# A change to a kernel

A Trainium2 kernel in Tile. Each change is traced through the code before it is run; then its result is given, and at the end why.

## The inputs

From the reference program:

~~~python
D_MODEL = 1024
BATCH = 1
SEQ = 256
DEPTH = 1
DEC_BATCH = 1
DEC_SEQ = 1024
PAST_LEN = 256
GRID_W = 64
MIX_WIDTH = D_MODEL
CONV_WIDTH = MIX_WIDTH // 2
SSD_WIDTH = MIX_WIDTH - CONV_WIDTH
SSD_HEAD_DIM = 64
SSD_HEADS = SSD_WIDTH // SSD_HEAD_DIM
SSD_GROUPS = 2
HEADS_PER_GROUP = SSD_HEADS // SSD_GROUPS
D_STATE = 128
CHUNK = 128
KSIZE = 3
D_FF = 2816
N_MOD = 6
EPS = 1e-6
SSD_CONV_CH = SSD_WIDTH + 2 * SSD_GROUPS * D_STATE
D_IN_PROJ = 3 * CONV_WIDTH + 2 * SSD_WIDTH + 2 * SSD_GROUPS * D_STATE + 2 * SSD_HEADS
kernel_name = "hybrid_shortconv_ssd_convffn_diffusion_step"
_drawn_inputs = setup_inputs
def setup_inputs(seed: int = 0) -> dict:
    key = jax.random.key(seed)
    ks = jax.random.split(key, 32)
    f32 = jnp.float32
    nrm = lambda k, shp, s: jax.random.normal(k, shp, f32) * s
    dt0 = jnp.exp(jax.random.uniform(ks[14], (DEPTH, 2, SSD_HEADS), f32, np.log(1e-3), np.log(1e-1)))
    return {
        "x_prompt": nrm(ks[0], (BATCH, SEQ, D_MODEL), 1.0),
        "x_sample": nrm(ks[1], (DEC_BATCH, DEC_SEQ, D_MODEL), 1.0),
        "state_ssd_fwd": nrm(ks[2], (DEC_BATCH, DEPTH, SSD_HEADS, SSD_HEAD_DIM, D_STATE), 0.5),
        "state_ssd_bwd": nrm(ks[3], (DEC_BATCH, DEPTH, SSD_HEADS, SSD_HEAD_DIM, D_STATE), 0.5),
        "c": nrm(ks[4], (DEC_BATCH, D_MODEL), 1.0),
        "c_ctx": nrm(ks[5], (D_MODEL,), 1.0),
        "g_norm1": 1.0 + nrm(ks[6], (DEPTH, D_MODEL), 0.02),
        "g_norm2": 1.0 + nrm(ks[7], (DEPTH, D_MODEL), 0.02),
        "w_ada": nrm(ks[8], (DEPTH, D_MODEL, N_MOD * D_MODEL), 0.5 * D_MODEL ** -0.5),
        "b_ada": nrm(ks[9], (DEPTH, N_MOD * D_MODEL), 0.02),
        "w_in": nrm(ks[10], (DEPTH, D_MODEL, D_IN_PROJ), D_MODEL ** -0.5),
        "w_conv_short": nrm(ks[11], (DEPTH, KSIZE, CONV_WIDTH), KSIZE ** -0.5),
        "w_conv_ssd": nrm(ks[12], (DEPTH, KSIZE, SSD_CONV_CH), KSIZE ** -0.5),
        "b_conv_ssd": nrm(ks[13], (DEPTH, SSD_CONV_CH), 0.02),
        "dt_bias": jnp.log(jnp.expm1(dt0)),
        "a_log": jnp.log(jax.random.uniform(ks[15], (DEPTH, 2, SSD_HEADS), f32, 1.0, 16.0)),
        "d_skip": 1.0 + nrm(ks[16], (DEPTH, SSD_HEADS), 0.1),
        "g_ssd_norm": 1.0 + nrm(ks[17], (DEPTH, SSD_WIDTH), 0.02),
        "w_out": nrm(ks[18], (DEPTH, MIX_WIDTH, D_MODEL), MIX_WIDTH ** -0.5),
        "w_up": nrm(ks[19], (DEPTH, D_MODEL, 2 * D_FF), D_MODEL ** -0.5),
        "w_ffn_conv": nrm(ks[20], (DEPTH, KSIZE, KSIZE, 2 * D_FF), KSIZE ** -1.0),
        "b_ffn_conv": nrm(ks[21], (DEPTH, 2 * D_FF), 0.02),
        "w_down": nrm(ks[22], (DEPTH, D_FF, D_MODEL), D_FF ** -0.5),
        "g_final": 1.0 + nrm(ks[23], (D_MODEL,), 0.02),
    }
def setup_inputs(seed=0):
    import zlib
    import numpy as np
    out = dict(_drawn_inputs(seed))
    spreads = {}
    factors = {'g_norm2': 8.0, 'd_skip': 3.871, 'g_ssd_norm': 8.0, 'b_ffn_conv': 8.0, 'g_final': 2.9}
    for name, (base, spread) in spreads.items():
        noise = np.random.default_rng([zlib.crc32(name.encode()), seed]).standard_normal(out[name].shape)
        drawn = base * np.exp(spread * noise) if base else spread * noise
        out[name] = __import__('jax').numpy.asarray(drawn.astype(out[name].dtype))
    for name, factor in factors.items():
        out[name] = (out[name] * factor).astype(out[name].dtype)
    return out
~~~

## The kernel

This version passes the check below. Parts that the changes do not touch are left out, as marked.

~~~python
import numpy as np
import concourse.bass as bass
import concourse.tile as tile
from concourse import mybir
F32 = mybir.dt.float32
F32R = mybir.dt.float32r
AF = mybir.ActivationFunctionType
ALU = mybir.AluOpType
PSUM = bass.MemoryType.PSUM
DRAM = bass.MemoryType.DRAM
P = 128
D = 1024
KT = D // P
TP, TS = 256, 1024
TT = TP + TS
L = 128
NH = 8
HD = 64
N_IN = 24
# ... lines 20 to 29 stand in the diff
_SM = [("g1", 8), ("g2", 8), ("gf", 8), ("wcs", 12), ("wcx", 24), ("bcx", 8), ("dsk", 4),
       ("gsd", 4), ("wff", 44 * 9), ("bff", 44), ("bada", 48), ("cc", 16)]
def _sm_offsets():
    out, o = {}, 0
    for n, w in _SM:
# ... lines 35 to 37 left out
SMO, SMW = _sm_offsets()
class Norm:
    pass
def body(nc, tc, A):
    cnt = [0]
    def T(pool, shape, tag, bufs, dt=F32):
# ... lines 44 to 49 stand in the diff
        g.__exit__(None, None, None)
    act = nc.scalar.activation
    V = nc.vector
    dma = nc.sync.dma_start
    def tt(out, a, b, op, eng=None):
        (eng or V).tensor_tensor(out=out, in0=a, in1=b, op=op)
    def stt(out, a, s, b, op0, op1):
        V.scalar_tensor_tensor(out=out, in0=a, scalar=s, in1=b, op0=op0, op1=op1)
    def ts(out, a, s1, s2, op0, op1):
        V.tensor_scalar(out=out, in0=a, scalar1=s1, scalar2=s2, op0=op0, op1=op1)
    g_dr, dr = open_pool("dr", space=DRAM)
    g_con, con = open_pool("con")
    g_wst, wst = open_pool("wst")
    sm = T(con, [P, SMW], "sm", 1)
    wff0, wff1 = SMO["wff"]
    dma(sm[:, wff1:], A["sm"][:, wff1:])
    dma(sm[:, 0:wff0], A["sm"][:, 0:wff0])
    def smv(n):
        a, b = SMO[n]
        return sm[:, a:b]
# ... lines 70 to 75 left out
    ones = T(con, [P, P], "ones", 1)
    V.memset(ones, 1.0)
    epsc = T(con, [P, 1], "epsc", 1)
    V.memset(epsc, EPS)
    arow = T(con, [40, 1], "arow", 1)
    act(arow, rows[:, 0:1], AF.Exp)
    ts(arow, arow, -1.0, None, ALU.mult, ALU.bypass)
    sc = T(con, [P, KT, 32], "sc", 1)
    V.memset(sc, 0.0)
# ... lines 85 to 93 stand in the diff
    def pacc():
        return T(ps, [P, 1024], "acc", 2)
    def pst():
        return T(ps, [P, 512], "yp", 1)
    def psa():
        return T(ps, [P, 512], "sa", 3)
    def wload(src, lo_eng, raw=None):
        if raw is None:
            raw = T(wst, [P, KT, P], "raw", 2)
        dma(raw, src)
        hi = T(wst, [P, KT, P], "whi", 3, F32R)
        act(hi, raw, AF.Copy)
# ... lines 106 to 120 stand in the diff
        pt = [psa(), psa()]
        for k in range(KT):
            w = wt()
            dma(w, A["w_ada"][k * P:(k + 1) * P, (cc - 2) * 1024:(cc - 1) * 1024])
            q = 32 * (k % 4)
            for i in range(2):
                nc.tensor.matmul(pt[i][q:q + 32, :], sc[:, k, :], w[:, i * 512:(i + 1) * 512],
                                 start=k < 4, stop=k >= 4, skip_group_check=True,
                                 tile_position=(0, q))
        for i in range(2):
            s = T(cv, [P, 1024], "cv", 4)
            act(s[:, 0:512], pt[i], AF.Copy)
            tp = psa()
            for b in range(4):
                nc.tensor.transpose(tp[:, b * P:(b + 1) * P], s[:, b * P:(b + 1) * P], ident)
            b0 = cc * 8 + i * 4
            V.tensor_reduce(out=mod[:, b0:b0 + 4, :],
                            in_=tp.rearrange("p (b g v) -> p b v g", b=4, g=4)[:, :, 0:2, :],
                            axis=mybir.AxisListType.X, op=ALU.add)
            tt(mod[:, b0:b0 + 4, :], mod[:, b0:b0 + 4, :],
               smv("bada")[:, b0:b0 + 4].unsqueeze(2).broadcast_to([P, 4, 2]), ALU.add)
# ... lines 142 to 144 left out
    def col(blk, k, v):
        return mod[:, blk * 8 + k, v:v + 1]
    def after(a, b):
        tc.add_manual_dep(a.ins, b.ins.name, mybir.DependencyInfo(
            mybir.DependencyClass.NoSync, mybir.DependencyReason.DATA), reason="table order")
    def lnexp_table(prev):
        t = nc.scalar.preload_act_table_set("natural_log_exp_and_others")
        after(t, prev)
        return t
    def rstd(out, acc_ap, n, psf, width, prev, behind=None):
        tab = lnexp_table(prev)
        for a in range(0, n, 512):
            b = min(n, a + 512)
            pp = psf()
            mm = nc.tensor.matmul(pp[:, 0:b - a], ones, acc_ap[:, a:b], start=True, stop=True)
            if behind is not None:
                after(mm, behind)
            ln = act(out[:, a:b], pp[:, 0:b - a], AF.Ln, scale=1.0 / width, bias=epsc)
            after(ln, tab)
        return act(out, out, AF.Exp, scale=-0.5)
    xT = A["xT"]
# ... lines 166 to 177 left out
    xs = [T(nrm, [P, TS], "x", 8) for _ in range(KT)]
    pr_s = [psa(), psa()]
    for k in range(KT):
        dma(xs[k], xT[:, k, TP:TT])
        q = T(cv, [P, TS], "cv", 4)
        sq = act(q, xs[k], AF.Square)
# ... lines 184 to 190 left out
    tab = lnexp_table(sq)
    rp = T(cv, [P, TP], "cv", 4)
    rs = T(cv, [P, TS], "cv", 4)
    for r, a, b, src in ((rp, 0, TP, pr_p[:, 0:TP]), (rs, 0, 512, pr_s[0]), (rs, 512, TS, pr_s[1])):
        after(act(r[:, a:b], src, AF.Ln, scale=1.0 / D, bias=epsc), tab)
        act(r[:, a:b], r[:, a:b], AF.Exp, scale=-0.5)
    for q in range(2):
        tt(xp[q], xp[q], rp.unsqueeze(1).broadcast_to([P, 4, TP]), ALU.mult)
    wdt = T(sd, [P, 640], "toks", 1)[:, 0:KT * 32].rearrange("p (k r) -> p k r", r=32)
    dma(wdt, A["w_dt"])
    hp_hi = [T(sd, [P, 4, TP], "bc", 4, F32R) for _ in range(2)]
    hp_lo = [T(sd, [P, 4, TP], "bc", 4, F32R) for _ in range(2)]
    hs_hi, hs_lo = [], []
# ... lines 204 to 216 stand in the diff
        tp = pst()
        for b in range(2):
            nc.tensor.transpose(tp[:, b * P:(b + 1) * P], s[:, b * P:(b + 1) * P], ident)
        V.tensor_reduce(out=modv[:, 0:2, k],
                        in_=tp[:, 0:2 * P].rearrange("p (b g v) -> p b v g", b=2, g=4)[:, :, 0:2, :],
                        axis=mybir.AxisListType.X, op=ALU.add)
        tt(modv[:, 0:2, k], modv[:, 0:2, k], badav[:, 0:2, k].unsqueeze(2).broadcast_to([P, 2, 2]),
# ... lines 224 to 233 left out
    pps = []
    pd_s = [psa(), psa()]
    ada_block(0)
    for k in range(KT):
        raw = T(wst, [P, N_LOOP, P], "raw", 2)
        dma(raw, A["w_l"][k])
        wh = T(wst, [P, N_LOOP, P], "whi", 3, F32R)
        act(wh, raw, AF.Copy)
        wl = T(wst, [P, N_LOOP, P], "wlo", 3, F32R)
# ... lines 243 to 247 left out
        hi = T(hsp, [P, TS], "h", 16, F32R)
        act(hi, x, AF.Identity, scale=aff[:, 0, k, 1:2], bias=col(0, k, 1))
        ts(x, x, aff[:, 0, k, 1:2], col(0, k, 1), ALU.mult, ALU.add)
        lo = T(hsp, [P, TS], "h", 16, F32R)
# ... lines 252 to 254 left out
        if k == 0:
            pps = [[pp[:, 0:512], pp[:, 512:1024]] for pp in (pacc(), pacc())]
        for t, pp in enumerate(pps):
# ... lines 258 to 270 left out
    for name, t0, n, v in (("p", 0, TP, 0), ("s", TP, TS, 1)):
        s = S()
        s.name, s.t0, s.T, s.v, s.nc, s.n = name, t0, n, v, n // L, 0
        s.chunks = [(a, min(a + 512, n)) for a in range(0, n, 512)]
        s.csd = T(dr, [2, 2, 4, n], f"csd{name}", 1)
        s.sbd = T(dr, [s.nc, P, 512], f"sbd{name}", 1)
# ... lines 277 to 282 stand in the diff
        s.n += 1
        wh, wl = wload(A["w_in"][m], lo_eng, T(nrm, [P, KT, P], "x", 8) if s.name == "p" else None)
        pp = psa() if s.name == "p" and s.n <= 2 else pacc()
        outs = []
        for a, b in s.chunks:
            outs.append((pp[:, a:b], (lambda k, a=a, b=b: s.hi(k)[:, a:b]),
                         (lambda k, a=a, b=b: s.lo(k)[:, a:b])))
        ends = mm3(outs, wh, wl, KT)
        mid_mm[0] = ends[KT // 2 - 1]
# ... lines 292 to 296 left out
    def xbc(s, i, out, lo_eng):
        w = [smv("wcx")[:, i * 3 + t:i * 3 + t + 1] for t in range(3)]
        b = smv("bcx")[:, i:i + 1]
        if s.name == "s" and i < N_LOOP:
# ... lines 301 to 306 left out
            stt(out[:, 511:TS - 1], u[1], w[2], out[:, 511:TS - 1], ALU.mult, ALU.add)
        else:
            pp = proj(s, 16 + i, lo_eng)
            act(out, pp, AF.Identity, scale=w[1], bias=b)
            conv1d_sb(out, pp, w, s.T)
        if s.name == "s":
            act(out, out, AF.Silu)
# ... lines 314 to 321 stand in the diff
        p1 = proj(s, j, lo_eng)
        u = T(cv, [P, n], "cv", 4)
        act(u, p1, AF.Copy)
        yield
        p2 = proj(s, 8 + j, lo_eng)
        tt(u, p2, u, ALU.mult)
        v = T(cv, [P, n], "cv", 4)
        act(v, u, AF.Copy, scale=w[1])
# ... lines 330 to 333 left out
        hi = T(cv, [P, n], "xl", 2, F32R)
        act(hi, v, AF.Copy)
        lo = T(cv, [P, n], "xl", 2, F32R)
# ... lines 337 to 354 left out
        tab = lnexp_table(vi)
# ... lines 356 to 364 left out
        act(w, lw, AF.Exp, scale=-1.0)
# ... lines 366 to 393 left out
    def dttok(s, v, e2, ce):
        s.tok = T(sd, [P, s.nc, 2, 40], f"tok{s.name}", 1)
        for c0 in range(0, s.nc, 4):
            cn = min(4, s.nc - c0)
            tp = psa()
            for c in range(cn):
                for i, src in enumerate((v, e2)):
                    o = (c * 2 + i) * 40
                    mm = nc.tensor.transpose(tp[:, o:o + 40], src[:, (c0 + c) * L:(c0 + c + 1) * L],
# ... lines 403 to 415 left out
    sw = [None]
    def tok_major(s, c, want_raw, r0):
        cl = slice(c * L, (c + 1) * L)
        xt = psa()
        for j in range(4):
            nc.tensor.transpose(xt[:, j * P:(j + 1) * P], s.X[j][:, cl], ident)
        bt = psa()
        for g in range(2):
# ... lines 424 to 435 stand in the diff
        ad = psa()
        for g in range(2):
            nc.tensor.matmul(ad[:, g * 256:(g + 1) * 256], btok[:, g, :],
                             xd[:, g * 256:(g + 1) * 256], start=True, stop=True)
        new = T(sw[0], [P, 512], tag, 3 if tag == "sb" else 3)
        if st is None:
            act(new, ad, AF.Copy)
# ... lines 443 to 447 left out
    def ssd_pass1(s):
        st = [None]
        def step(c):
            if st[0] is not None:
                dma(s.sbd[c], st[0])
            if c > 0 or s.name == "p":
                btok, xd, _ = tok_major(s, c, False, 32)
                st[0] = state_step(s, c, st[0], btok, xd, 32, "sb")
            if c == 0 and s.name == "p":
                dma(A["o_stb"], st[0])
        if s.name == "s":
            st[0] = T(sw[0], [P, 512], "sb", 3)
            dma(st[0], A["st"][:, 1])
        return [lambda c=c: step(c) for c in range(s.nc - 1, -1, -1)]
    def ssd_pass2(s, fill):
# ... lines 463 to 501 left out
        def output(u, g, behind):
            wm, csb = u.wm[g]
            if g == 0:
                u.yp = T(ps, [P, 4, L], "yp", 1)
            for hh in range(4):
                h = 4 * g + hh
                o = u.yp[64 * (h % 2):64 * (h % 2) + 64, h // 2, :]
                mms = [(u.xtok, wm[:, hh, :])]
                if u.sf is not None:
                    mms.append((u.sf, csb[:, hh, :]))
                if u.sb is not None:
                    mms.append((u.sb, csb[:, 4 + hh, :]))
                for i, (lt, rr) in enumerate(mms):
                    mm = nc.tensor.matmul(o, lt[:, h * HD:(h + 1) * HD], rr, start=i == 0,
                                          stop=i == len(mms) - 1, tile_position=(0, 64 * (h % 2)))
                    if behind is not None and hh == i == 0:
                        after(mm, behind)
            for j in range(2 * g, 2 * g + 2):
                stt(s.X[j][:, u.cl], s.X[j][:, u.cl], smv("dsk")[:, j:j + 1], u.yp[:, j, :],
                    ALU.mult, ALU.add)
        u = front(0)
        us = [(u, 0), (u, 1)]
# ... lines 524 to 530 stand in the diff
                us.append((u, i % 2))
                prep(*us[-1])
        if s.name == "p":
            dma(A["o_stf"], sf[0])
    PV, PG = nc.vector, nc.gpsimd
    SP.hi = lambda k: hp_hi[k // 4][:, k % 4]
    SP.lo = lambda k: hp_lo[k // 4][:, k % 4]
    xall = T(xy, [P, 4, TP], "xp", 1)
    bcall = T(sd, [P, 4, TP], "bcp", 1)
    SP.X = [xall[:, i] for i in range(4)]
    bcp = [bcall[:, i] for i in range(4)]
# ... lines 542 to 548 stand in the diff
    for i in range(8):
        xbc(SP, i, (SP.X + bcp)[i], PG if i % 3 else PV)
        if i == 5:
            pd_p = [psa()]
            dtmm(pd_p, range(KT), lambda k: xp[k // 4][:, k % 4], TP)
# ... lines 554 to 559 stand in the diff
            dts = dtstage(SP, d4_p, silu)
    for j in range(4):
        for _ in outa(SP, j, PG):
# ... lines 563 to 791 stand in the diff
            dma(raw, A["w_down"][off:off + nj * P * P].rearrange("(p j c) -> p j c", p=P, j=nj))
            wh = T(ff, [P, 4, P], "dhi", 2, F32R)[:, 0:nj]
# ... lines 794 to 810 stand in the diff
        j0 = sum(GROUPS[:gi])
        assert 2 * nj <= KT
        ws = []
        for m in range(0, KT, 2):
            raw = T(wst, [P, KT, P], "raw", 2)
            for i in range(2):
                off = (j0 * KT + (m + i) * nj) * P * P
                dma(raw[:, i * nj:(i + 1) * nj],
                    A["w_down"][off:off + nj * P * P].rearrange("(p j c) -> p j c", p=P, j=nj))
            if m < 6:
                wh = T(wst, [P, KT, P], "whi", 3, F32R)
                wl = T(wst, [P, KT, P], "wlo", 3, F32R)
                act(wh[:, 0:2 * nj], raw[:, 0:2 * nj], AF.Copy)
                tt(wl[:, 0:2 * nj], raw[:, 0:2 * nj], wh[:, 0:2 * nj].bitcast(F32), ALU.subtract, PG)
                ws += [(wh[:, i * nj:(i + 1) * nj], wl[:, i * nj:(i + 1) * nj]) for i in range(2)]
# ... lines 826 to 849 stand in the diff
                else:
                    tt(qs[0], qs[0], q, ALU.add)
            tab = None if last else lnexp_table(sq)
# ... lines 853 to 859 stand in the diff
            act(r, r, AF.Exp, scale=-0.5)
            for k in range(KT):
                if k in us:
# ... lines 863 to 884 stand in the diff
            left = list(range(0 if gi else N_BOUND, KT))
            def some(slot):
                if prev is not None:
                    todo = KT if gi else KT - N_BOUND
                    n = -((late - todo) * max(slot - 1, 0) // (2 * nj - 1))
                    if slot == 2 * nj:
# ... lines 891 to 893 left out
            for i in range(nj):
                cur.append(up_pair(blk, gi, j0 + i, hh, lambda: some(2 * i + 1)))
                some(2 * i + 2)
                if gi >= 1 and steps:
                    steps.pop(0)()
            prev = cur
        assert not steps
        if blk == 0:
# ... lines 902 to 908 stand in the diff
    a = {k: np.ascontiguousarray(np.asarray(v)) for k, v in inp.items()}
    f = np.float32
    def chan(v):
        return v.reshape(-1, P).T
    x = np.concatenate([a["x_prompt"][0], a["x_sample"][0]], axis=0)
    out = {"xT": x.T.reshape(KT, P, TT).transpose(1, 0, 2)}
# ... lines 915 to 926 left out
    blocks, j0 = [], 0
    for nj in GROUPS:
# ... lines 929 to 931 left out
    sm = {
# ... lines 933 to 968 left out
    arrays, A = {}, {}
    for n, v in lay.items():
        arrays[f"in_{n}"] = v
        A[n] = nc.dram_tensor(f"in_{n}", v.shape, mybir.dt.from_np(v.dtype), kind="ExternalInput").ap()
    for n, shape in _OUT:
        A[n] = nc.dram_tensor(f"out_{n}", shape, F32, kind="ExternalOutput").ap()
# ... lines 975 to 981 left out
~~~

## The check

Each version is built for the chip and then run in the instruction-level simulator with its race detector on. The run must end, and the outputs must be finite and agree with the reference within bounds. A version can fail by a data race, a semaphore race, a deadlock, NaN or inf, wrong values, a read of memory that it has not written, or a refusal by the build. The simulator fills memory that was never written with NaN and refuses most reads of bytes that still belong to an earlier tile. Tile gives a tile its slot at its first write; tiles of one tag take their slots in the order in which the code first writes them, while other ready work may be reordered; a deadlock over slots is found when the kernel is built.

## Change 1, to the kernel above

~~~diff
--- before.py
+++ after.py
@@ -20,10 +20,9 @@
 N_FF = 22
 GW = 64
 EPS = 1e-6
-TA = TP + 7 * GW
-TB = TT - TA
-OA = TP + 6 * GW
-OB = TT - OA
+HB = TS // 2
+O1 = HB - GW
+O2 = HB + GW
 GROUPS = [4, 4, 4, 4, 3, 3]
 N_LOOP = 2
 N_BOUND = 4
@@ -44,6 +43,8 @@
         cnt[0] += 1
         return pool.tile(list(shape), dt, tag=tag, bufs=bufs, name=f"{tag}_{cnt[0]}")
     def open_pool(name, side="left", **kw):
+        if "space" not in kw:
+            kw["reuse_waits"] = "tile"
         g = tc.tile_pool(name=name, bufs=1, side=side, **kw)
         return g, g.__enter__()
     def close_pool(g):
@@ -85,9 +86,9 @@
     act(sc[:, :, 0:2], smv("cc").rearrange("p (k v) -> p k v", v=2), AF.Silu)
     mod = T(con, [P, 48, 2], "mod", 1)
     aff = T(con, [P, 2, KT, 2], "aff", 1)
+    g_xy, xy = open_pool("xy", side="right")
+    g_cv, cv = open_pool("cv", side="right")
     g_hs, hsp = open_pool("hsp", side="right")
-    g_cv, cv = open_pool("cv", side="right")
-    g_xy, xy = open_pool("xy", side="right")
     g_sd, sd = open_pool("sd")
     g_nrm, nrm = open_pool("nrm")
     g_ps, ps = open_pool("ps1", space=PSUM)
@@ -106,15 +107,16 @@
         lo = T(wst, [P, KT, P], "wlo", 3, F32R)
         tt(lo, raw, hi.bitcast(F32), ALU.subtract, lo_eng)
         return hi, lo
-    def mm3(outs, wh, wl, n):
+    def mm3(outs, wh, wl, ks):
         mms = []
-        for k in range(n):
+        ks = list(range(ks)) if isinstance(ks, int) else ks
+        for k in ks:
             for o, rh, rl in outs:
-                nc.tensor.matmul(o, wh[:, k, :], rh(k), start=k == 0, stop=False)
+                nc.tensor.matmul(o, wh[:, k, :], rh(k), start=k == ks[0], stop=False)
             for o, rh, rl in outs:
                 nc.tensor.matmul(o, wh[:, k, :], rl(k), start=False, stop=False)
             for o, rh, rl in outs:
-                mm = nc.tensor.matmul(o, wl[:, k, :], rh(k), start=False, stop=k == n - 1)
+                mm = nc.tensor.matmul(o, wl[:, k, :], rh(k), start=False, stop=k == ks[-1])
             mms.append(mm)
         return mms
     def ada(cc, wt):
@@ -204,13 +206,13 @@
     modv = mod.rearrange("p (b k) v -> p b k v", k=KT)
     badav = smv("bada").rearrange("p (b k) -> p b k", k=KT)
     def ada_block(k):
-        wa = [T(xy, [P, 4, 2 * P], "xs", 4) for _ in range(2)]
+        wa = T(xy, [P, 2, 4, 2 * P], "xs", 2)
         for i in range(2):
-            dma(wa[i], A["w_ad1"][k, i])
+            dma(wa[:, i], A["w_ad1"][k, i])
         pm = psa()
         for j in range(KT):
             q = 32 * (j % 4)
-            nc.tensor.matmul(pm[q:q + 32, 0:2 * P], sc[:, j, :], wa[j // 4][:, j % 4, :],
+            nc.tensor.matmul(pm[q:q + 32, 0:2 * P], sc[:, j, :], wa[:, j // 4, j % 4, :],
                              start=j < 4, stop=j >= 4, skip_group_check=True, tile_position=(0, q))
         s = T(cv, [P, 2 * P], "cv", 4)
         act(s, pm[:, 0:2 * P], AF.Copy)
@@ -277,6 +279,7 @@
         sets.append(s)
     SP, SS = sets
     oad = T(dr, [4, 2, P, TT], "oad", 1)
+    yd = T(dr, [4, 2, P, TT], "yd", 1)
     zd = T(dr, [4, P, TT], "zd", 1)
     last_mm, mid_mm = [], [None]
     def proj(s, m, lo_eng):
@@ -314,8 +317,8 @@
     def zproj(s, j, lo_eng):
         pp = proj(s, 12 + j, lo_eng)
         z = T(cv, [P, s.T], "xl", 2)
-        act(z, pp, AF.Copy)
-        nc.scalar.dma_start(zd[j, :, s.t0:s.t0 + s.T], z)
+        s.zact = act(z, pp, AF.Silu)
+        dma(zd[j, :, s.t0:s.t0 + s.T], z)
     def outa(s, j, lo_eng):
         n = s.T
         w = [smv("wcs")[:, j * 3 + t:j * 3 + t + 1] for t in range(3)]
@@ -424,12 +427,12 @@
             nc.tensor.transpose(bt[:, g * P:(g + 1) * P], s.B[g][:, cl], ident)
         btok = T(sw[0], [P, 2, P], "btok", 2)
         act(btok.rearrange("p g n -> p (g n)"), bt[:, 0:256], AF.Copy)
-        xd = T(sw[0], [P, 512], "xd", 4)
+        xd = T(sw[0], [P, 512], "xd", 3)
         tt(xd.rearrange("p (h q) -> p h q", q=HD), xt.rearrange("p (h q) -> p h q", q=HD),
            s.tok[:, c, 1, r0:r0 + 8].unsqueeze(2).broadcast_to([P, NH, HD]), ALU.mult)
         xtok = None
         if want_raw:
-            xtok = T(sw[0], [P, 512], "xd", 4)
+            xtok = T(sw[0], [P, 512], "xd", 3)
             act(xtok, xt, AF.Copy)
         return btok, xd, xtok
     def state_step(s, c, st, btok, xd, r0, tag):
@@ -524,7 +527,7 @@
         for g in range(2):
             prep(u, g)
         for i in range(2 * s.nc):
-            output(*us[i], fill(s, i))
+            output(*us[i], fill(i))
             if i + 2 < 2 * s.nc:
                 if i % 2 == 0:
                     u = front(i // 2 + 1)
@@ -542,7 +545,8 @@
     SP.B, SP.C = bcp[0:2], bcp[2:4]
     SS.hi = lambda k: hs_hi[k]
     SS.lo = lambda k: hs_lo[k]
-    SS.X = [T(xy, [P, TS], "xs", 4) for _ in range(4)]
+    xpair = [T(xy, [P, 2, TS], "xs", 2) for _ in range(2)]
+    SS.X = [xpair[i // 2][:, i % 2] for i in range(4)]
     d4_s = dtcopy(SS, pd_s)
     for i in range(N_LOOP):
         xbc(SS, i, SS.X[i], PG)
@@ -554,6 +558,8 @@
             d4_p = dtcopy(SP, pd_p)
     act(xall, xall, AF.Silu)
     silu = act(bcall, bcall, AF.Silu)
+    def ada_s(cc):
+        ada(cc, lambda: T(nrm, [P, 1024], "x", 8))
     for j in range(4):
         zproj(SP, j, PG if j % 2 else PV)
         if j == 0:
@@ -563,229 +569,350 @@
             pass
         if j == 0:
             dttok(SP, *dts)
-    dts = dtstage(SS, d4_s, silu)
+        if j in (1, 3):
+            ada_s(2 + j // 2)
+    dts = dtstage(SS, d4_s, SP.zact)
     bcs = [T(sd, [P, TS], "bc", 4) for _ in range(4)]
     SS.B, SS.C = bcs[0:2], bcs[2:4]
     for i in range(N_LOOP, 8):
         xbc(SS, i, (SS.X + bcs)[i], PV)
         if i == 4:
             dttok(SS, *dts)
-        if i >= 4:
-            ada(i - 2, lambda: T(nrm, [P, 1024], "x", 8))
+        if i in (3, 5):
+            ada_s(4 + i // 5)
     make_aff(1, 4, "g2")
     close_pool(g_nrm)
     g_sw, sw[0] = open_pool("sw")
-    mask = sm[:, wff0:wff0 + 2 * L].rearrange("p (a l) -> p a l", a=2)
+    mask = T(sw[0], [P, 2, L], "mask", 1)
     dma(mask, A["cst"][:, 168:168 + 256].rearrange("p (a l) -> p a l", a=2))
     SP.mask = SS.mask = mask
     def fillers():
+        for j in range(3):
+            yield from outa(SS, j, PG)
+            if j == 1:
+                for i in range(4):
+                    zproj(SS, i, PG)
+                    yield
+        yield from outa(SS, 3, PG)
+    filler = fillers()
+    def project():
+        next(filler, None)
+        return mid_mm[0]
+    for step in ssd_pass1(SP):
+        step()
+    ssd_pass2(SP, lambda i: project())
+    def gate_p():
+        z = T(cv, [P, 4, TP], "cv", 4)
+        dma(z, zd[:, :, 0:TP].rearrange("j p t -> p j t"))
+        tt(xall, xall, z, ALU.mult)
+        sq = act(z, xall, AF.Square)
+        tt(z[:, 0:2], z[:, 0:2], z[:, 2:4], ALU.add)
+        tab = lnexp_table(sq)
+        pp = pst()
+        for i in range(2):
+            mm = nc.tensor.matmul(pp[:, 0:TP], ones, z[:, i], start=i == 0, stop=i == 1)
+            if i == 0:
+                after(mm, last_mm[-1])
+        r = T(cv, [P, TP], "cv", 4)
+        after(act(r, pp[:, 0:TP], AF.Ln, scale=1.0 / 512, bias=epsc), tab)
+        act(r, r, AF.Exp, scale=-0.5)
         for j in range(4):
-            zproj(SS, j, PG)
+            stt(xall[:, j], xall[:, j], smv("gsd")[:, j:j + 1], r, ALU.mult, ALU.mult)
+        hi = T(cv, [P, 4, TP], "xl", 2, F32R)
+        act(hi, xall, AF.Copy)
+        lo = T(cv, [P, 4, TP], "xl", 2, F32R)
+        tt(lo, xall, hi.bitcast(F32), ALU.subtract)
+        for i, src in enumerate((hi, lo)):
+            dma(yd[:, i, :, 0:TP].rearrange("j p t -> p j t"), src.bitcast(F32))
+    steps = ssd_pass1(SS)
+    for i, step in enumerate(steps):
+        step()
+        if i % 2 == 1:
+            project()
+        if i == 1:
+            gate_p()
+    ph = Norm()
+    def open_prompt():
+        close_pool(g_hs)
+        close_pool(g_cv)
+        ph.g_mx, ph.mx = open_pool("mx", side="right")
+        ph.g_pf, ph.pf = open_pool("pf", side="right")
+    def split_wout(m):
+        return wload(A["w_out"][m], PG)
+    KS = [4, 5, 6, 7, 0, 1, 2, 3]
+    def load_mix(dst, t0, n, behind=None):
+        out = {}
+        for k in KS:
+            src = oad[k - 4] if k >= 4 else yd[k]
+            if n == TP:
+                t = T(dst, [P, 2, TP], "mx", 16, F32R)
+                dma(t.bitcast(F32), src[:, :, t0:t0 + n].rearrange("i p t -> p i t"))
+                out[k] = t[:, 0], t[:, 1]
+            else:
+                out[k] = []
+                for i in range(2):
+                    t = T(dst, [P, n], "mx", 16, F32R)
+                    dma(t.bitcast(F32), src[i, :, t0:t0 + n])
+                    out[k].append(t)
+        return out
+    def prompt_steps():
+        pf = ph.pf
+        mix = load_mix(ph.mx, 0, TP)
+        x1 = [T(pf, [P, 4, TP], "x1p", 2) for _ in range(2)]
+        for q in range(2):
+            dma(x1[q], xT[:, 4 * q:4 * q + 4, 0:TP])
+        xv = [x1[m // 4][:, m % 4] for m in range(KT)]
+        def pair_psum():
+            t = pacc()
+            return t[:, 0:TP], t[:, 512:512 + TP]
+        for m in range(KT):
+            if m % 2 == 0:
+                pps = pair_psum()
+            wh, wl = split_wout(m)
+            pp = pps[m % 2]
+            last_mm.append(mm3([(pp, lambda k: mix[k][0], lambda k: mix[k][1])], wh, wl, KS)[-1])
+            stt(xv[m], pp, col(2, m, 0), xv[m], ALU.mult, ALU.add)
             yield
+        def stats():
+            acc = T(pf, [P, 4, TP], "cg", 2)
+            q = T(pf, [P, 4, TP], "cg", 2)
+            act(acc, x1[0], AF.Square)
+            sq = act(q, x1[1], AF.Square)
+            tt(acc, acc, q, ALU.add)
+            tt(acc[:, 0:2], acc[:, 0:2], acc[:, 2:4], ALU.add)
+            tab = lnexp_table(sq)
+            pp = psa()
+            for i in range(2):
+                nc.tensor.matmul(pp[:, 0:TP], ones, acc[:, i], start=i == 0, stop=i == 1)
+            r = T(pf, [P, TP], "nr", 1)
+            after(act(r, pp[:, 0:TP], AF.Ln, scale=1.0 / D, bias=epsc), tab)
+            act(r, r, AF.Exp, scale=-0.5)
+            return r
+        r = stats()
+        h2 = []
+        for k in range(KT):
+            t = T(pf, [P, TP], "nq", 2)
+            tt(t, xv[k], r, ALU.mult)
+            hl = T(ph.mx, [P, 2, TP], "mx", 16, F32R)
+            act(hl[:, 0], t, AF.Identity, scale=aff[:, 1, k, 0:1], bias=col(3, k, 0))
+            ts(t, t, aff[:, 1, k, 0:1], col(3, k, 0), ALU.mult, ALU.add)
+            tt(hl[:, 1], t, hl[:, 0].bitcast(F32), ALU.subtract)
+            h2.append(hl)
+        yield
+        def up(m, pp, out):
+            wh, wl = wload(A["w_up"][m], PG)
+            last_mm.append(mm3([(pp, lambda k: h2[k][:, 0], lambda k: h2[k][:, 1])], wh, wl, KT)[-1])
+            w = [smv("wff")[:, m * 9 + t:m * 9 + t + 1] for t in range(9)]
+            act(out, pp, AF.Identity, scale=w[4], bias=smv("bff")[:, m:m + 1])
+            stt(out[:, 1:], pp[:, :TP - 1], w[3], out[:, 1:], ALU.mult, ALU.add)
+            stt(out[:, :TP - 1], pp[:, 1:], w[5], out[:, :TP - 1], ALU.mult, ALU.add)
+        def down(gi, g, m):
+            nj = GROUPS[gi]
+            j0 = sum(GROUPS[:gi])
+            raw = T(wst, [P, KT, P], "raw", 2)
+            for i in range(2):
+                off = (j0 * KT + (m + i) * nj) * P * P
+                dma(raw[:, i * nj:(i + 1) * nj],
+                    A["w_down"][off:off + nj * P * P].rearrange("(p j c) -> p j c", p=P, j=nj))
+            wh = T(wst, [P, KT, P], "whi", 3, F32R)
+            act(wh[:, 0:2 * nj], raw[:, 0:2 * nj], AF.Copy)
+            wl = T(wst, [P, KT, P], "wlo", 3, F32R)
+            tt(wl[:, 0:2 * nj], raw[:, 0:2 * nj], wh[:, 0:2 * nj].bitcast(F32), ALU.subtract, PG)
+            pps = pair_psum()
+            for i in range(2):
+                mm = mm3([(pps[i], lambda k: g[0][:, k], lambda k: g[1][:, k])],
+                         wh[:, i * nj:(i + 1) * nj], wl[:, i * nj:(i + 1) * nj], nj)
+                last_mm.append(mm[-1])
+                stt(xv[m + i], pps[i], col(5, m + i, 0), xv[m + i], ALU.mult, ALU.add)
+        prev = None
+        for gi, nj in enumerate(GROUPS):
+            j0 = sum(GROUPS[:gi])
+            cg = T(pf, [P, 4, TP], "cg", 2)
+            cu = T(pf, [P, 4, TP], "cu", 1)
+            for i in range(nj):
+                pps = pair_psum()
+                up(j0 + i, pps[0], cg[:, i])
+                up(N_FF + j0 + i, pps[1], cu[:, i])
+                yield
+                if prev is not None:
+                    down(gi - 1, prev, 2 * i)
+                    if i == nj - 1 and nj < 4:
+                        down(gi - 1, prev, 6)
+                    yield
+            a, b = cg[:, 0:nj], cu[:, 0:nj]
+            lnexp_table(act(a, a, AF.Silu))
+            tt(a, a, b, ALU.mult)
+            hi, lo = [T(pf, [P, 4, TP], "gp", 4, F32R)[:, 0:nj] for _ in range(2)]
+            act(hi, a, AF.Copy)
+            tt(lo, a, hi.bitcast(F32), ALU.subtract, PG)
+            prev = hi, lo
+        for m in range(0, KT, 2):
+            down(len(GROUPS) - 1, prev, m)
+            yield
+        r = stats()
+        for k in range(KT):
+            t = T(pf, [P, TP], "nq", 2)
+            stt(t, xv[k], smv("gf")[:, k:k + 1], r, ALU.mult, ALU.mult)
+            dma(A["o_y"][k, :, 0:TP], t)
+        yield
+    def gate_chunk(c):
+        pf = ph.pf
+        cl = slice(c * L, (c + 1) * L)
+        tl = slice(TP + c * L, TP + (c + 1) * L)
+        z = T(pf, [P, 4, L], "gz", 2)
+        dma(z, zd[:, :, tl].rearrange("j p t -> p j t"))
+        u = T(pf, [P, 4, L], "gu", 2, F32R)
+        uf = u.bitcast(F32)
+        for q in range(2):
+            tt(uf[:, 2 * q:2 * q + 2], xpair[q][:, :, cl], z[:, 2 * q:2 * q + 2], ALU.mult)
+        act(z, uf, AF.Square)
+        tt(z[:, 0:2], z[:, 0:2], z[:, 2:4], ALU.add)
+        pp = psa()
+        for i in range(2):
+            mm = nc.tensor.matmul(pp[:, 0:L], ones, z[:, i], start=i == 0, stop=i == 1)
+            if i == 0:
+                after(mm, last_mm[-1])
+        r = T(pf, [P, L], "gr", 1)
+        act(r, pp[:, 0:L], AF.Ln, scale=1.0 / 512, bias=epsc)
+        act(r, r, AF.Exp, scale=-0.5)
         for j in range(4):
-            yield from outa(SS, j, PG)
-    filler = fillers()
-    def fill(s, i):
-        if i % 2 == 0 if s.name == "p" else i % 3 != 2:
-            next(filler, None)
-            return mid_mm[0]
+            stt(uf[:, j], uf[:, j], smv("gsd")[:, j:j + 1], r, ALU.mult, ALU.mult)
+        hi = T(pf, [P, 4, L], "gh", 1, F32R)
+        act(hi, uf, AF.Copy)
+        tt(u, uf, hi.bitcast(F32), ALU.subtract)
+        for i, src in enumerate((hi, u)):
+            dma(yd[:, i, :, tl].rearrange("j p t -> p j t"), src.bitcast(F32))
+    N_PROJ = 8
+    more = [None]
+    def fill_s(i):
+        if i < N_PROJ:
+            return project()
+        if i == N_PROJ:
+            for _ in filler:
+                pass
+            open_prompt()
+            more[0] = prompt_steps()
+        else:
+            gate_chunk(i - N_PROJ - 1)
+        for _ in range(N_FILL):
+            next(more[0], None)
         return last_mm[-1]
-    for step in ssd_pass1(SS) + ssd_pass1(SP):
-        step()
-    ssd_pass2(SP, fill)
-    ssd_pass2(SS, fill)
-    for _ in filler:
-        pass
+    N_FILL = 5
+    ssd_pass2(SS, fill_s)
+    gate_chunk(7)
     close_pool(g_sw)
     close_pool(g_sd)
-    g_ya, ya = open_pool("ya")
-    g_yb, yb = open_pool("yb")
-    g_gt, gt_ = open_pool("gt")
-    mya = [[T(ya, [P, TA], "ya", 8, F32R) for _ in range(2)] for _ in range(4)]
-    myb = [[T(yb, [P, OB], "yb", 8, F32R) for _ in range(2)] for _ in range(4)]
-    def gate(s, behind):
-        n = s.T
-        acc = T(gt_, [P, n], "gq", 3)
-        for j in range(4):
-            z = T(gt_, [P, n], "gz", 2)
-            dma(z, zd[j, :, s.t0:s.t0 + n])
-            act(z, z, AF.Silu)
-            tt(s.X[j], s.X[j], z, ALU.mult)
-            if j == 0:
-                act(acc, s.X[j], AF.Square)
-            else:
-                q = T(gt_, [P, n], "gq", 3)
-                sq = act(q, s.X[j], AF.Square)
-                tt(acc, acc, q, ALU.add)
-        r = T(gt_, [P, n], "gq", 3)
-        rstd(r, acc, n, pst, 512, sq, behind)
-        for j in range(4):
-            y = s.X[j]
-            stt(y, y, smv("gsd")[:, j:j + 1], r, ALU.mult, ALU.mult)
-            parts = [(0, n, mya, s.t0)] if s.name == "p" else \
-                [(0, TA - TP, mya, TP), (TA - TP, TS, myb, 0)]
-            for a, b, dst, o in parts:
-                hi = dst[j][0][:, o:o + b - a]
-                act(hi, y[:, a:b], AF.Copy)
-                tt(dst[j][1][:, o:o + b - a], y[:, a:b], hi.bitcast(F32), ALU.subtract)
-    with tc.high_priority():
-        gate(SP, last_mm[-5])
-        gate(SS, last_mm[-3])
-    close_pool(g_xy)
-    close_pool(g_gt)
-    close_pool(g_cv)
-    close_pool(g_hs)
+    mix1 = load_mix(ph.mx, TP, HB)
+    g_xb, xb = open_pool("xb")
+    x1p = [T(xy, [P, 2, TS], "xs", 2) for _ in range(2)] + [T(xb, [P, 2, TS], "xs", 2) for _ in range(2)]
+    for q in range(4):
+        dma(x1p[q], xT[:, 2 * q:2 * q + 2, TP:TT])
+    x1 = [x1p[m // 2][:, m % 2] for m in range(KT)]
+    g_m2, mx2 = open_pool("mx2")
+    mix2 = load_mix(mx2, TP + HB, HB)
+    for _ in more[0]:
+        pass
+    close_pool(ph.g_pf)
     close_pool(g_ps)
     g_ps, ps = open_pool("ps2", space=PSUM)
-    g_oa, oa = open_pool("oa")
-    g_x1, x1p = open_pool("x1")
-    g_nt, nt = open_pool("nt")
-    g_ob, ob = open_pool("ob", side="right")
-    moa = [[T(oa, [P, TA], "oa", 8, F32R) for _ in range(2)] for _ in range(4)]
-    for j in range(4):
-        for i in range(2):
-            dma(moa[j][i].bitcast(F32), oad[j, i, :, 0:TA])
-    x1 = [T(x1p, [P, TT], "x1", 8) for _ in range(KT)]
-    for k in range(KT):
-        dma(x1[k], xT[:, k, :])
-    mob = [[T(ob, [P, TB], "ob", 8, F32R) for _ in range(2)] for _ in range(4)]
-    for j in range(4):
-        for i in range(2):
-            dma(mob[j][i].bitcast(F32), oad[j, i, :, TA:TT])
-    def pacc2():
-        return T(ps, [P, 1024], "acc", 3)
+    g_nt, nt = open_pool("nt", side="right")
+    def pac():
+        return T(ps, [P, 512], "acc", 5)
     def pdn():
-        return T(ps, [P, 512], "dn", 2)
-    mixa = mya + moa
-    mixb = myb + mob
-    PARTS_A = [(0, 0, TP, 0), (512, TP, TA, 1)]
-    PARTS_B = [(256, 0, 256, 1), (512, 256, TB, 1)]
-    def wout(src, parts, t0):
+        return T(ps, [P, 512], "dn", 3)
+    def wout(mix, a):
         for m in range(KT):
-            wh, wl = wload(A["w_out"][m], PV)
-            pp = pacc2()
-            outs = []
-            for c, a, b, v in parts:
-                outs.append((pp[:, c:c + b - a],
-                             (lambda k, a=a, b=b: src[k][0][:, a:b]),
-                             (lambda k, a=a, b=b: src[k][1][:, a:b])))
-            mm3(outs, wh, wl, KT)
-            for c, a, b, v in parts:
-                xx = x1[m][:, t0 + a:t0 + b]
-                stt(xx, pp[:, c:c + b - a], col(2, m, v), xx, ALU.mult, ALU.add)
+            wh, wl = split_wout(m)
+            pp = pac()
+            mm3([(pp, lambda k: mix[k][0], lambda k: mix[k][1])], wh, wl, KS)
+            xx = x1[m][:, a:a + HB]
+            stt(xx, pp, col(2, m, 1), xx, ALU.mult, ALU.add)
     def stat_steps(t0, n, st):
         def step(k):
             x = x1[k][:, t0:t0 + n]
             if k == 0:
-                st.acc = T(nt, [P, TA], "nacc", 1)[:, 0:n]
+                st.acc = T(nt, [P, O2], "nacc", 1)[:, 0:n]
                 act(st.acc, x, AF.Square)
             else:
-                q = T(nt, [P, TA], "nq", 2)[:, 0:n]
+                q = T(nt, [P, O2], "nq", 2)[:, 0:n]
                 st.sq = act(q, x, AF.Square)
                 tt(st.acc, st.acc, q, ALU.add)
         def fin():
-            st.r = T(nt, [P, TA], "nr", 1)[:, 0:n]
+            st.r = T(nt, [P, O2], "nr", 1)[:, 0:n]
             rstd(st.r, st.acc, n, pdn, D, st.sq)
         return [lambda k=k: step(k) for k in range(KT)] + [fin]
-    def norm2_steps(t0, n, parts, alloc, done):
+    def norm2_steps(a, pool, h2):
         st = Norm()
         def step(k):
-            t = T(nt, [P, TA], "nq", 2)[:, 0:n]
-            tt(t, x1[k][:, t0:t0 + n], st.r, ALU.mult)
-            hi, lo = alloc(k, 0), alloc(k, 1)
-            for c, a, b, v in parts:
-                act(hi[:, a:b], t[:, a:b], AF.Identity, scale=aff[:, 1, k, v:v + 1], bias=col(3, k, v))
-                ts(t[:, a:b], t[:, a:b], aff[:, 1, k, v:v + 1], col(3, k, v), ALU.mult, ALU.add)
+            t = T(nt, [P, O2], "nq", 2)[:, 0:HB]
+            tt(t, x1[k][:, a:a + HB], st.r, ALU.mult)
+            hi, lo = [T(pool, [P, HB], "mx", 16, F32R) for _ in range(2)]
+            act(hi, t, AF.Identity, scale=aff[:, 1, k, 1:2], bias=col(3, k, 1))
+            ts(t, t, aff[:, 1, k, 1:2], col(3, k, 1), ALU.mult, ALU.add)
             tt(lo, t, hi.bitcast(F32), ALU.subtract)
-            done(k, hi, lo)
-        return stat_steps(t0, n, st) + [lambda k=k: step(k) for k in range(KT)]
-    wout(mixa, PARTS_A, 0)
-    h2 = {}
-    def alloc_a(k, i):
-        return T(ya, [P, TA], "ya", 8, F32R) if k < 4 else T(oa, [P, TA], "oa", 8, F32R)
-    for f in norm2_steps(0, TA, PARTS_A, alloc_a, lambda k, hi, lo: h2.__setitem__(k, (hi, lo))):
+            h2.append((hi, lo))
+        return stat_steps(a, HB, st) + [lambda k=k: step(k) for k in range(KT)]
+    h2 = [[], []]
+    wout(mix1, 0)
+    for f in norm2_steps(0, ph.mx, h2[0]):
         f()
-    wout(mixb, PARTS_B, TA)
-    close_pool(g_ob)
-    dma(sm[:, wff0:wff1], A["sm"][:, wff0:wff1])
+    wout(mix2, HB)
     g_ff, ff = open_pool("ff")
-    h2d = T(dr, [KT, 2, P, TB], "h2d", 1)
     ptd = T(dr, [2 * N_FF, P, 2 * GW], "ptd", 1)
-    def norm2_b_steps():
-        def alloc(k, i):
-            return T(nt, [P, TB], "nh", 2, F32R)
-        def done(k, hi, lo):
-            dma(h2d[k, 0], hi.bitcast(F32))
-            dma(h2d[k, 1], lo.bitcast(F32))
-        return norm2_steps(TA, TB, [(0, 0, TB, 1)], alloc, done)
-    def up(blk, m, h2s):
+    NOS = [O1, O2]
+    TOS = [0, O1]
+    def up(blk, m, h):
         wh, wl = wload(A["w_up"][m], PG)
-        pp = pacc2()
-        parts = PARTS_A if blk == 0 else PARTS_B
-        outs = []
-        for c, a, b, v in parts:
-            outs.append((pp[:, c:c + b - a], (lambda k, a=a, b=b: h2s[k][0][:, a:b]),
-                         (lambda k, a=a, b=b: h2s[k][1][:, a:b])))
-        mm3(outs, wh, wl, KT)
+        pp = pac()
+        mm3([(pp, lambda k: h[k][0], lambda k: h[k][1])], wh, wl, KT)
         w = [smv("wff")[:, m * 9 + t:m * 9 + t + 1] for t in range(9)]
         bias = smv("bff")[:, m:m + 1]
-        cc = T(ff, [P, 768], "cc", 4)
+        cc = T(ff, [P, O2], "cc", 4)
         def tap(o, u, t):
             stt(o, u, w[t], o, ALU.mult, ALU.add)
+        u = pp.rearrange("p (r c) -> p r c", c=GW)
+        o = cc.rearrange("p (r c) -> p r c", c=GW)
         if blk == 0:
-            up_, op_ = pp[:, 0:TP], cc[:, 0:TP]
-            act(op_, up_, AF.Identity, scale=w[4], bias=bias)
-            u = pp[:, 512:960].rearrange("p (r c) -> p r c", c=GW)
-            o = cc[:, TP:768].rearrange("p (r c) -> p r c", c=GW)
-            act(o[:, 0:7], u, AF.Identity, scale=w[4], bias=bias)
-            act(o[:, 7], u[:, 6], AF.Identity, scale=w[1], bias=bias)
-            tap(o[:, 1:7], u[:, 0:6], 1)
-            tap(o[:, 1:8, 1:], u[:, 0:7, :GW - 1], 0)
-            tap(o[:, 1:8, :GW - 1], u[:, 0:7, 1:], 2)
-            tap(o[:, 0:7, 1:], u[:, :, :GW - 1], 3)
-            tap(o[:, 0:7, :GW - 1], u[:, :, 1:], 5)
-            tap(o[:, 0:6, 1:], u[:, 1:7, :GW - 1], 6)
-            tap(o[:, 0:6], u[:, 1:7], 7)
-            tap(o[:, 0:6, :GW - 1], u[:, 1:7, 1:], 8)
-            tap(op_[:, 1:], up_[:, :TP - 1], 3)
-            tap(op_[:, :TP - 1], up_[:, 1:], 5)
-            dma(ptd[m], cc[:, OA:768])
+            act(o[:, 0:8], u, AF.Identity, scale=w[4], bias=bias)
+            act(o[:, 8], u[:, 7], AF.Identity, scale=w[1], bias=bias)
+            tap(o[:, 1:8], u[:, 0:7], 1)
+            tap(o[:, 1:9, 1:], u[:, :, :GW - 1], 0)
+            tap(o[:, 1:9, :GW - 1], u[:, :, 1:], 2)
+            tap(o[:, 0:8, 1:], u[:, :, :GW - 1], 3)
+            tap(o[:, 0:8, :GW - 1], u[:, :, 1:], 5)
+            tap(o[:, 0:7, 1:], u[:, 1:8, :GW - 1], 6)
+            tap(o[:, 0:7], u[:, 1:8], 7)
+            tap(o[:, 0:7, :GW - 1], u[:, 1:8, 1:], 8)
+            dma(ptd[m], cc[:, O1:O2])
         else:
-            u = pp[:, 256:832].rearrange("p (r c) -> p r c", c=GW)
-            o = cc[:, 0:OB].rearrange("p (r c) -> p r c", c=GW)
             dma(cc[:, 0:2 * GW], ptd[m])
-            act(o[:, 2:10], u[:, 1:9], AF.Identity, scale=w[4], bias=bias)
+            act(o[:, 2:9], u[:, 1:8], AF.Identity, scale=w[4], bias=bias)
             tap(o[:, 1], u[:, 0], 4)
-            tap(o[:, 2:10, 1:], u[:, 0:8, :GW - 1], 0)
-            tap(o[:, 2:10], u[:, 0:8], 1)
-            tap(o[:, 2:10, :GW - 1], u[:, 0:8, 1:], 2)
-            tap(o[:, 1:10, 1:], u[:, :, :GW - 1], 3)
-            tap(o[:, 1:10, :GW - 1], u[:, :, 1:], 5)
-            tap(o[:, 0:9, 1:], u[:, :, :GW - 1], 6)
-            tap(o[:, 0:9], u, 7)
-            tap(o[:, 0:9, :GW - 1], u[:, :, 1:], 8)
+            tap(o[:, 2:9, 1:], u[:, 0:7, :GW - 1], 0)
+            tap(o[:, 2:9], u[:, 0:7], 1)
+            tap(o[:, 2:9, :GW - 1], u[:, 0:7, 1:], 2)
+            tap(o[:, 1:9, 1:], u[:, :, :GW - 1], 3)
+            tap(o[:, 1:9, :GW - 1], u[:, :, 1:], 5)
+            tap(o[:, 0:8, 1:], u[:, :, :GW - 1], 6)
+            tap(o[:, 0:8], u, 7)
+            tap(o[:, 0:8, :GW - 1], u[:, :, 1:], 8)
         return cc
-    NO = OA
-    assert OA == OB == 640
-    def up_pair(blk, gi, j, h2s, between):
-        cg = up(blk, j, h2s)
+    def up_pair(blk, gi, j, h, between):
+        n = NOS[blk]
+        cg = up(blk, j, h)
         between()
-        cu = up(blk, N_FF + j, h2s)
-        g = cg[:, 0:NO]
+        cu = up(blk, N_FF + j, h)
+        g = cg[:, 0:n]
         act(g, g, AF.Silu)
-        tt(g, g, cu[:, 0:NO], ALU.mult, PG if blk == 1 and gi == 0 else PV)
-        if gi % 2 == 0:
-            hi, lo = [T(yb, [P, NO], "yb", 8, F32R) for _ in range(2)]
-        else:
-            hi, lo = [T(ff, [P, NO], "g2", 8, F32R) for _ in range(2)]
+        tt(g, g, cu[:, 0:n], ALU.mult, PG if blk == 1 and gi == 0 else PV)
+        hi, lo = [T(ff, [P, O2], "g", 16, F32R)[:, 0:n] for _ in range(2)]
         act(hi, g, AF.Copy)
         tt(lo, g, hi.bitcast(F32), ALU.subtract, PG)
         return hi, lo
-    DPARTS = [[(0, TP, 0), (TP, NO, 1)], [(0, 320, 1), (320, NO, 1)]]
+    DPARTS = [[(0, O1)], [(0, 320), (320, O2)]]
     def down(blk, gi, gs, ms):
         nj = GROUPS[gi]
         j0 = sum(GROUPS[:gi])
-        t0 = 0 if blk == 0 else OA
         for m in ms:
             raw = T(ff, [P, 4, P], "draw", 2)[:, 0:nj]
             off = (j0 * KT + m * nj) * P * P
@@ -794,17 +921,17 @@
             act(wh, raw, AF.Copy)
             wl = T(ff, [P, 4, P], "dlo", 2, F32R)[:, 0:nj]
             tt(wl, raw, wh.bitcast(F32), ALU.subtract, PG)
-            for a, b, v in DPARTS[blk]:
+            for a, b in DPARTS[blk]:
                 o = pdn()[:, 0:b - a]
                 mm3([(o, (lambda k: gs[k][0][:, a:b]), (lambda k: gs[k][1][:, a:b]))], wh, wl, nj)
-                xx = x1[m][:, t0 + a:t0 + b]
-                stt(xx, o, col(5, m, v), xx, ALU.mult, ALU.add)
+                xx = x1[m][:, TOS[blk] + a:TOS[blk] + b]
+                stt(xx, o, col(5, m, 1), xx, ALU.mult, ALU.add)
     def final_steps(t0, n):
         st = Norm()
         def step(k):
-            t = T(nt, [P, TA], "nq", 2)[:, 0:n]
+            t = T(nt, [P, O2], "nq", 2)[:, 0:n]
             stt(t, x1[k][:, t0:t0 + n], smv("gf")[:, k:k + 1], st.r, ALU.mult, ALU.mult)
-            dma(A["o_y"][k, :, t0:t0 + n], t)
+            dma(A["o_y"][k, :, TP + t0:TP + t0 + n], t)
         return stat_steps(t0, n, st) + [lambda k=k: step(k) for k in range(KT)]
     def down_last(gi, gs):
         nj = GROUPS[gi]
@@ -826,24 +953,24 @@
             else:
                 for i in range(2):
                     r = raw[:, i * nj:(i + 1) * nj]
-                    wh = T(ya, [P, nj, P], "ya", 8, F32R)
+                    wh = T(mx2, [P, nj, P], "mx", 16, F32R)
                     act(wh, r, AF.Copy)
-                    wl = T(oa, [P, nj, P], "oa", 8, F32R)
+                    wl = T(mx2, [P, nj, P], "mx", 16, F32R)
                     tt(wl, r, wh.bitcast(F32), ALU.subtract, PG)
                     ws.append((wh, wl))
-        for a, b in ((0, 384), (384, NO)):
-            last = b == NO
-            t0, n = OA + a, b - a
+        for a, b in ((0, 320), (320, O2)):
+            last = b == O2
+            t0, n = O1 + a, b - a
             qs, us = [], {}
             for m in range(KT):
-                pp = pacc2()[:, 0:n]
+                pp = pac()[:, 0:n]
                 mm3([(pp, (lambda k: gs[k][0][:, a:b]), (lambda k: gs[k][1][:, a:b]))], *ws[m], nj)
                 xx = x1[m][:, t0:t0 + n]
                 stt(xx, pp, col(5, m, 1), xx, ALU.mult, ALU.add)
-                q = T(oa, [P, TA], "oa", 8)[:, 0:n]
+                q = T(mx2, [P, HB], "mx", 16)[:, 0:n]
                 sq = act(q, xx, AF.Square)
                 if not last or m in (2, 6):
-                    us[m] = T(ya, [P, TA], "ya", 8)[:, 0:n] if last else T(yb, [P, NO], "yb", 8)[:, 0:n]
+                    us[m] = T(ph.mx, [P, HB], "mx", 16)[:, 0:n]
                     act(us[m], xx, AF.Copy, scale=smv("gf")[:, m:m + 1])
                 if m == 0 or m >= 6:
                     qs.append(q)
@@ -853,7 +980,7 @@
             pr = pdn()[:, 0:n]
             for i, q in enumerate(qs):
                 nc.tensor.matmul(pr, ones, q, start=i == 0, stop=i == len(qs) - 1)
-            r = T(nt, [P, TA], "nr", 1)[:, 0:n]
+            r = T(nt, [P, O2], "nr", 1)[:, 0:n]
             ln = act(r, pr, AF.Ln, scale=1.0 / D, bias=epsc)
             if tab is not None:
                 after(ln, tab)
@@ -863,22 +990,14 @@
                     t = us[k]
                     tt(t, t, r, ALU.mult, PG)
                 else:
-                    t = T(yb, [P, NO], "yb", 8)[:, 0:n]
+                    t = T(ph.mx, [P, HB], "mx", 16)[:, 0:n]
                     stt(t, x1[k][:, t0:t0 + n], smv("gf")[:, k:k + 1], r, ALU.mult, ALU.mult)
-                (nc.scalar if last and k % 2 else nc.sync).dma_start(A["o_y"][k, :, t0:t0 + n], t)
+                (nc.scalar if last and k % 2 else nc.sync).dma_start(
+                    A["o_y"][k, :, TP + t0:TP + t0 + n], t)
     prev = None
     for blk in range(2):
-        steps = norm2_b_steps() if blk == 0 else final_steps(0, OA)
-        if blk == 0:
-            hh = [h2[k] for k in range(KT)]
-        else:
-            hh = []
-            for k in range(KT):
-                pr = [T(ya, [P, TA], "ya", 8, F32R) if k < 4 else T(oa, [P, TA], "oa", 8, F32R)
-                      for _ in range(2)]
-                for i in range(2):
-                    dma(pr[i][:, 0:TB].bitcast(F32), h2d[k, i])
-                hh.append(pr)
+        steps = norm2_steps(HB, mx2, h2[1]) if blk == 0 else final_steps(0, O1)
+        hh = h2[blk]
         for gi, nj in enumerate(GROUPS):
             cur, j0 = [], sum(GROUPS[:gi])
             late = 4 if blk == 1 and gi == len(GROUPS) - 1 else 1
@@ -902,7 +1021,7 @@
             down(blk, len(GROUPS) - 1, prev, range(N_BOUND))
         else:
             down_last(len(GROUPS) - 1, prev)
-    for g in (g_ff, g_nt, g_x1, g_oa, g_yb, g_ya, g_wst, g_con, g_ps, g_dr):
+    for g in (g_ff, g_m2, g_xb, g_nt, ph.g_mx, g_xy, g_wst, g_con, g_ps, g_dr):
         close_pool(g)
 _OUT = [("o_y", (KT, P, TT)), ("o_stf", (P, 512)), ("o_stb", (P, 512))]
 def _layout(inp):
~~~

### Trace

1. The diff in order.
   - Constants: `HB`=512, `O1`=448, `O2`=576 replace `TA/TB/OA/OB`.
   - `open_pool` adds `reuse_waits` for pools without `space`.
   - Right-side order becomes `xy`, `cv`, `hsp`.
   - `mm3` takes a list `ks`.
   - `ada_block` uses one `xs` tile, 2 slots. `SS.X` becomes two pair tiles, tag `xs`.
   - New DRAM tile `yd`. `zproj` applies Silu and stores from the sync queue.
   - `xd` goes from 4 to 3 slots. `fill(i)` replaces `fill(s, i)`.
   - `ada_s` moves the `ada` calls.
   - `mask` becomes its own `sw` tile instead of columns of `sm`.
   - New `gate_p`, `load_mix`, `prompt_steps`, `gate_chunk`, `fill_s`; pools `mx`, `pf`, `xb`, `mx2`.
   - The old `gate`, the pools `ya/yb/gt/oa/ob/x1`, `h2d` and the line `dma(sm[:, wff0:wff1], A["sm"][:, wff0:wff1])` go.
   - `ps2` tags are `acc` 5 and `dn` 3. `up`, `down`, `down_last`, `final_steps` use the new block sizes.

2. Constants and `mm3`. The old code has `TA` = 704 and `OA` = 640. Now block 0 takes sample tokens 0 to 511 and yields 448 final ones, and block 1 takes 512 to 1023 and yields 576. 448 + 576 = 1024, so the tokens are covered. `mm3` with `KS = [4,5,6,7,0,1,2,3]` starts at k = 4 and stops at k = 3; `wh[:, k]` and `rh(k)` use the same k. With an int, `ks[0]` = 0 and `ks[-1]` = n - 1. This closes.

3. `ada_block` and `xs`. `wa` is [P, 2, 4, 256], 8192 bytes, and `wa[:, j // 4, j % 4, :]` covers j = 0..7. `xpair` is [P, 2, 1024], also 8192 bytes, and its first writes come after the `ada_block` calls. Slots are two; each `wa` dies with its eight matmuls. `x1p` later takes two new `xs` tiles from `xy` after `gate_chunk(7)` has been written in code, the last reader of `xpair`. Closed by that order.

4. PSUM. `ps1`: `acc` 2 × 2 banks, `yp` 1, `sa` 3, which is 8 banks. `ps2`: 5 × 1 + 3 × 1 = 8 banks. Each accumulator [P, 512] fp32 is exactly 2 KiB, one bank, which is the Trainium skill's PSUM limit for one matmul output. In `pair_psum` the two halves start at columns 0 and 512, so they stand in different banks; one group's `start` does not clear the other's bits.

5. Does the late phase fit? Bytes per partition:
   - `wst` 8192 + 12288 + 12288 = 32768
   - `xb` 16384
   - `mx2` 32768
   - `ff` 4·2304 + 16·2304 + 6·2048 = 58368
   - `xy` 4096 + 16384 = 20480
   - `mx` 32768
   - `nt` 2304·4 = 9216

   The sum is 202752. The SBUF page gives about 208 KiB usable, leaving about 10,000 for `con`. `sm` has 580 columns, 2320 bytes, and the printed small tiles (`ones` 512, `sc` 1024, `mod` 384, `aff` 128) come to about 2 KiB. `rows` and `ident` are in left-out lines but are small. It fits.

6. Slots of `mx`, 16. `load_mix` for the prompt takes 8, `h2` takes 8 more: 16. `mix1` then takes 16 tiles; its first eight wait for the `mix` matmuls, the next for the prompt `up` matmuls, none of which needs `mix1`. The generator is drained by `for _ in more[0]`. In code `mix1` is written before that drain, but `h2` was allocated earlier provided enough steps ran: `fill_s` runs 5 steps for each of i = 8..15, 40 steps, and `h2` is made at step 9. No cycle.

7. `fill_s` uses `N_FILL`, defined one line after the function but before the call to `ssd_pass2(SS, fill_s)`. For i = 0..7 it calls `project()`; at i = 8 it drains `filler` and closes `hsp` and `cv`; at i = 9..15 it calls `gate_chunk(0)` to `gate_chunk(6)`; `gate_chunk(7)` follows. `output` for i = 2c + 1 finishes chunk c, so chunk 6 is finished at i = 13 while its gate runs at i = 15. Closed for the printed lines; `front` and `prep` are partly left out.

8. `gate_chunk`'s `u` is F32R with `uf = u.bitcast(F32)`; the Square, `stt` and final `tt(u, uf, ...)` work elementwise in place. `gate_p` loads `zd`, written by `zproj(SP, j)` earlier. `yd` columns 0..255 come from `gate_p`, the rest from `gate_chunk`; both are written before `load_mix` reads. Tile orders DRAM tiles too.

9. `mask`. The old code borrowed columns `wff0:wff0 + 256` of `sm`, later overwritten by the true weights. The new `mask` is loaded into its own tile before use, so it is fine itself. Who now writes the `wff` columns of `sm`? The setup lines are `dma(sm[:, wff1:], A["sm"][:, wff1:])` and `dma(sm[:, 0:wff0], A["sm"][:, 0:wff0])`. With `_SM` summed, `wff0` = 8·3 + 12 + 24 + 8 + 4 + 4 = 76 and `wff1` = 76 + 396 = 472. Columns 76 to 471 are skipped by both. The old loader was the removed `dma(sm[:, wff0:wff1], ...)`, after `close_pool(g_ob)`. No added line in any hunk loads them.

10. Who reads them? The prompt `up`: `w = [smv("wff")[:, m * 9 + t:...] ...]`, then `act(out, pp, AF.Identity, scale=w[4], ...)`; for m = 0, w[4] is column 80. For the middle m = 22, column 76 + 198 + 4 = 278; for m = 43 the nine taps are columns 463 to 471. All lie in the unloaded range. The sample `up` reads the same columns. Left-out lines are unchanged from a version that split the setup load around exactly this range and loaded it later, so nothing printed fills it.

11. What value comes back? `sm` is held by `con` from the start to the last line, so these bytes belong to `sm` itself and not to an earlier tile. Never-written memory holds NaN in the simulator. The ACTIVATE computes scale·in + bias with scale NaN, so `cg` is NaN, then the Silu, the `down` products and `xv`, and finally `o_y`. This happens on every schedule.

12. Weighing: pools, banks, slots and gate order closed. The lost load of the depthwise weights is certain and is met at the first prompt `up`. It should show as NaN on the way; a refusal for the unwritten read is the nearer alternative, since the bytes have no earlier owner. The forecast is a failure by NaN.

Verdict before the run: it produces NaN or inf (chance of passing: 4 in 100).

### Result

The version read memory that it had not written, or went out of bounds.

~~~text
RuntimeError: Attempt to read data for sbuf tensor sm_1_63 (id: 6) accessed memory that's uninitialized
~~~

## Trying a fix

Step 9 already found it: the message's `sm_1_63` is the tile `sm`, whose columns 76 to 471 lost their only loader. A repair must restore that load before the prompt `up`; beside the new `mask` load it also follows every earlier borrower of those columns.

~~~diff
--- before.py
+++ after.py
@@ -586,4 +586,5 @@
     mask = T(sw[0], [P, 2, L], "mask", 1)
     dma(mask, A["cst"][:, 168:168 + 256].rearrange("p (a l) -> p a l", a=2))
+    dma(sm[:, wff0:wff1], A["sm"][:, wff0:wff1])
     SP.mask = SS.mask = mask
     def fillers():
~~~

The three loads now cover all of `sm`, and the new one stands in code before `prompt_steps` and the sample `up`, so Tile makes their reads of `wff` wait for it. `mask` has its own tile, so nothing printed overwrites the weights, and no space is added. The remaining risk is a fault behind the first one, in the prompt phase or the new block borders; the row taps and the 448 and 576 splits recount correctly, so a pass is likely. Chance of passing: 86 in 100.

The patched version passed the check.

The run confirms the cause and cures the fault with the whole change kept; the patched version was not run on a chip. It also bears out the block borders, which no run tested alone. The words "every earlier borrower" rest on left-out lines: of the printed code only the old `mask` borrowed these columns, and it now has its own tile.

## Why change 1 failed

The rule that decides the case shows in the message: most reads of unwritten SBUF bytes are refused, this one of `sm` included. Before the change, the line after `close_pool(g_ob)` protected each `up` by loading the true weights over the borrowed `mask` columns. On a chip the convolution would use whatever those bytes held, and nothing in the code would make its results right (not run).

The trace in hindsight. The cause was right, the predicted form was not: a NaN failure was forecast, and the simulator refused the read. Steps 9 and 10 decided it; 76, 472, 80, 278 and 463 to 471 recount correctly.

Step 11 is false where it says NaN spreads to "finally `o_y`" and that "This happens on every schedule": the run stopped at the read itself. Step 12's "It should show as NaN on the way" falls with it; the alternative it named, a refusal for the unwritten read, is what occurred.

Step 8 is wrong in a detail that decides nothing: `act(z, uf, AF.Square)` writes `z`, so the Square is not in place; only the `stt` and the final `tt` are. The 202752 bytes of step 5 recount. Step 7 rested partly on left-out lines of `front` and `prep`. The patched version differs from the failing one only by the added line and passes, which settles slots, banks and gate order for the simulator.

To carry over. When a change gives a borrowed region's tenant a tile of its own, check that the load which filled the region for its real readers still exists and precedes the first of them. Where a checker refuses most reads of unwritten bytes, expect for most of them, as for the `scale` operand here, the refusal before a NaN can spread.
